# A change to a kernel

A Trainium2 kernel in Tile. Each change is traced through the code before it is run; then its result is given, and at the end why.

## The inputs

From the reference program:

~~~python
D_MODEL = 1024
BATCH = 1
SEQ = 256
DEPTH = 1
HEAD_DIM = 64
GRID_W = 64
NA_HEADS = 8
NA_WIN_ROWS = 8
NA_WIN_COLS = 16
NA_QCOL_BLOCK = 16
NA_KCOL_BLOCK = NA_QCOL_BLOCK + NA_WIN_COLS
DIL_CONFIGS = ((128, 1), (512, 4), (2048, 16))
DIL_HEADS_PER_GROUP = 4
DIL_N_GROUPS = len(DIL_CONFIGS)
DIL_QBLOCK = 64
ROT_DIM = HEAD_DIM // 4
ROPE_THETA = 500000.0
NA_WIDTH = NA_HEADS * HEAD_DIM
DIL_WIDTH = DIL_N_GROUPS * DIL_HEADS_PER_GROUP * HEAD_DIM
DIL_OUT_WIDTH = DIL_HEADS_PER_GROUP * HEAD_DIM
IN_WIDTH = 3 * NA_WIDTH + 3 * DIL_WIDTH + 2 * D_MODEL
PEER_HEADS = 8
PEER_NKEYS = 128
PEER_NEXPERTS = PEER_NKEYS * PEER_NKEYS
PEER_QDIM = 256
PEER_TOPK = 16
PEER_CHUNK = 256
PLE_DIM = 256
RMS_EPS = 1e-6
CHUNK = 64
Q_BLOCK = 128
MIX_WIDTH = D_MODEL
POOL_WIDTH = MIX_WIDTH // 2
POOL_WINDOWS = (2, 4, 8, 16)
POOL_GROUPS = len(POOL_WINDOWS)
POOL_GROUP_DIM = POOL_WIDTH // POOL_GROUPS
ATTN_WIDTH = MIX_WIDTH - POOL_WIDTH
DIFF_HEAD_DIM = 64
D_FF = 2816
EPS = 1e-6
def setup_inputs(seed=0):
    out = dict(first_inputs(seed))
    for name, value in second_inputs(seed + 1).items():
        if name != "x":
            out[name + "_2"] = value
    return out
def setup_inputs(seed=0):
    import zlib
    import numpy as np
    out = dict(_drawn_inputs(seed))
    spreads = {}
    factors = {'qk_norm_na': 3.072,
     'qk_norm_dil': 3.832,
     'norm_ple': 5.058,
     'lambda_q1_2': 2.919,
     'conv_b_2': 5.147,
     'pool_scale_2': 2.752,
     'attn_norm_g_2': 3.005,
     'norm_ffn_g_2': 3.534}
    for name, (base, spread) in spreads.items():
        noise = np.random.default_rng([zlib.crc32(name.encode()), seed]).standard_normal(out[name].shape)
        drawn = base * np.exp(spread * noise) if base else spread * noise
        out[name] = jnp.asarray(drawn.astype(out[name].dtype))
    for name, factor in factors.items():
        out[name] = (out[name] * factor).astype(out[name].dtype)
    return out
~~~

## The kernel

This version passes the check below. Parts that the changes do not touch are left out, as marked.

~~~python
from contextlib import ExitStack, contextmanager
import numpy as np
import concourse.bass as bass
import concourse.tile as tile
from concourse import mybir
from concourse._compat import with_exitstack
F32 = mybir.dt.float32
F32R = mybir.dt.float32r
F16 = mybir.dt.float16
BF = mybir.dt.bfloat16
I32 = mybir.dt.int32
U32 = mybir.dt.uint32
AF = mybir.ActivationFunctionType
OP = mybir.AluOpType
AX = mybir.AxisListType
PSUM = bass.MemoryType.PSUM
P = 128
S = 256
D = 1024
KD = D // P
EPS = 1e-6
NEG = -1.0e30
NKEY = 128
TOPK = 16
NROUTE = 48
NFIRST = 112
TAIL = 2
LJ = 1
TPLE = 3
TMIX = 3
RP = 2
PA = 2
PB = 2
PC = 0
PD = 1
PE_ = 2
PF = 1
# ... lines 38 to 41 left out
DP = 1
ROWAT = 1
DSQ = ((0, 0),)
EARLY = 4
HOOK = 3
ROW2 = 2
KORDER = (0, 2, 1, 3, 4, 6, 5, 7)
WARM = 8
QSTEP = 2
USTEP = 1
STEPS = (2, 1, 2)
WIDTH = (3, 6)
MIX_ORDER = (4, 5, 6, 0, 1, 2, 3, 7)
GSCALE = 16384.0
NPAIR = 22
G_MIX, G_FFN, G_PLE, G_MIX2, G_FFN2 = 0, 8, 16, 24, 32
QK_NA, QK_DIL, P_SCALE, A_GAIN, CONV_W, CONV_B = 40, 42, 44, 48, 52, 184
N_SMALL = 228
C_ID, C_BONE, C_INVF = 0, 128, 256
N_CONST = 257
ROW = [TOPK // (r + 1) for r in range(TOPK)]
OFF = [sum(ROW[:r]) for r in range(TOPK)]
NCAND = sum(ROW)
class HL:
    def __init__(self, hi, lo):
        self.hi, self.lo = hi, lo
    def __getitem__(self, i):
        return HL(self.hi[i], self.lo[i])
class Stream:
    def __init__(self, ctx, tc, nc, units, raw_bufs=4, part_bufs=3):
        self.tc, self.nc, self.units = tc, nc, units
        self.raw_bufs, self.ahead = raw_bufs, part_bufs - 1
        self.raw_pool = ctx.enter_context(tc.tile_pool(name="wraw", bufs=raw_bufs))
        self.part_pools = [ctx.enter_context(tc.tile_pool(name="wpart", bufs=part_bufs))]
        self.raw, self.part = {}, {}
        self.product = None
        self.loaded = self.split_to = self.used = 0
    def extend(self, ctx, bufs):
        self.part_pools.append(ctx.enter_context(self.tc.tile_pool(name="wpart2", bufs=bufs)))
        self.ahead += bufs
    def pieces(self, i, w):
        return [slice(0, w)] if i else [slice(0, w // 2), slice(w // 2, w)]
    def load(self, n):
        while self.loaded < min(n, len(self.units)):
            src = self.units[self.loaded]
            w = src.shape[1]
            r = self.raw_pool.tile([P, 1024], F32, name="wr", tag="wr")
            for c in self.pieces(self.loaded, w):
                self.nc.sync.dma_start(r[:, c], src[:, c])
            self.raw[self.loaded] = (r, w)
            self.loaded += 1
    def split(self, n):
        while self.split_to < min(n, len(self.units)):
            i = self.split_to
            self.load(i + 1)
            r, w = self.raw.pop(i)
            pool = self.part_pools[i % len(self.part_pools)]
            hi = pool.tile([P, 1024], F32R, name="wh", tag="wh")
            lo = pool.tile([P, 1024], F32R, name="wl", tag="wl")
            for c in self.pieces(i, w):
                self.last = [self.nc.scalar.activation(hi[:, c], r[:, c], AF.Copy).ins,
                             self.nc.vector.tensor_tensor(lo[:, c], r[:, c], hi[:, c].bitcast(F32), op=OP.subtract).ins]
            self.part[i] = HL(hi, lo)
            self.split_to += 1
            self.load(self.split_to + self.raw_bufs)
    @contextmanager
    def first(self):
        with ExitStack() as order:
            for e in self.last + ([] if self.product is None else [self.product]):
                order.enter_context(self.tc.issue_after(e))
            yield
    def get(self, ahead=None):
        i = self.used
        self.split(i + 1 + (self.ahead if ahead is None else ahead))
        self.used += 1
        return self.part.pop(i)
class Background:
    def __init__(self, stream):
        self.stream = stream
        self.jobs = []
        self.width = 1
    def add(self, gen):
        self.jobs.append(gen)
    def step(self, n=1):
        for _ in range(n):
            done = []
            for job in self.jobs[:self.width]:
                try:
                    with self.stream.first():
                        next(job)
                except StopIteration:
                    done.append(job)
            self.jobs = [j for j in self.jobs if j not in done]
    def drain(self):
        while self.jobs:
            self.step()
class Order:
    def __init__(self, tc, nc):
        self.tc, self.nc = tc, nc
        self.engines = [e.engine for e in (nc.tensor, nc.vector, nc.scalar)]
        self.start = self.stop = None
        self.last = {}
    def edge(self, after, before):
        info = mybir.DependencyInfo(mybir.DependencyClass.NoSync, mybir.DependencyReason.DATA)
        self.tc.add_manual_dep(after, before.name, info, reason="order")
    def in_turn(self, ins):
        for i, j in zip(ins, ins[1:]):
            self.edge(j.ins, i.ins)
    def begin(self):
        self.close()
        self.start, self.last = len(self.nc.cur_bb.bb.instructions), {}
    def end(self):
        if self.start is None:
            return
        for i in self.nc.cur_bb.bb.instructions[self.start:]:
            if i.engine in self.engines:
                if i.engine in self.last:
                    self.edge(i, self.last[i.engine])
                self.last[i.engine] = i
        self.start, self.stop = None, len(self.nc.cur_bb.bb.instructions)
    def close(self):
        if self.stop is None:
            return
        for i in self.nc.cur_bb.bb.instructions[self.stop:]:
            if i.engine in self.last and i.engine in self.engines[1:]:
                self.edge(i, self.last[i.engine])
        self.stop = None
def pause(n):
    for _ in range(n):
        yield
def run(gen):
    for _ in gen:
        pass
@with_exitstack
def block_kernel(ctx, tc, nc, a, out, dbg=None):
    TT, TS, STT, ACT = nc.vector.tensor_tensor, nc.vector.tensor_scalar, nc.vector.scalar_tensor_tensor, nc.scalar.activation
    MM = nc.tensor.matmul
    def debug(name, ap):
        if dbg is not None and name in dbg:
            nc.sync.dma_start(dbg[name], ap)
    cst = ctx.enter_context(tc.tile_pool(name="cst", bufs=1))
    keep = ctx.enter_context(tc.tile_pool(name="keep", bufs=1))
    pmm = ctx.enter_context(tc.tile_pool(name="pmm", bufs=2, space=PSUM))
    ptr = ctx.enter_context(tc.tile_pool(name="ptr", bufs=2, space=PSUM))
    def even(pool, shape, name, dtype=F32, bufs=None):
        t = pool.tile([P, 512 // (4 if dtype in (F32, U32) else 2)], dtype, name=name, **({} if bufs is None else {"bufs": bufs}))
        n = int(np.prod(shape))
        v = t[:, :n]
        if len(shape) > 1:
            v = v.rearrange("p (a b) -> p a b", a=shape[0])
        return v
    x = keep.tile([P, 2, D], F32, name="x")
    def load_x(n):
        for t in range(2):
            c = slice(n * 512, (n + 1) * 512)
            nc.sync.dma_start(x[:, t, c], a["x"][t][:, c])
    ident = cst.tile([P, P], F32, name="ident")
    nc.scalar.dma_start(ident, a["con"][:, :P])
    load_x(0)
    small = cst.tile([P, N_SMALL], F32, name="small")
    nc.scalar.dma_start(small, a["small"])
    nc.scalar.preload_act_table_set("natural_log_exp_and_others")
    eps = cst.tile([P, 1], F32, name="eps")
    nc.vector.memset(eps, EPS)
    ones = cst.tile([P, P], F32, name="ones")
    nc.vector.memset(ones, 1.0)
    p = ptr.tile([P, P], F32, name="warm", tag="mm")
    for i in range(WARM):
        nc.tensor.matmul(p, lhsT=ones, rhs=ones, start=True, stop=True)
    mhalf = cst.tile([P, 2], F32, name="mhalf")
    nc.vector.memset(mhalf, -0.5)
    identb = cst.tile([P, P], BF, name="identb")
    nc.vector.tensor_copy(identb, ident)
    sums = cst.tile([P, 8], F32, name="sums")
    cst.tile([P, 32], F32, name="room")
# ... lines 217 to 234 left out
    for g in range(NPAIR):
        units += [a["w_up"][g], a["w_up"][NPAIR + g]]
        if g > 2:
            units.append(a["w_down"][g - 3])
    units += [a["w_down"][g] for g in range(NPAIR - 3, NPAIR)]
    st = Stream(ctx, tc, nc, units, raw_bufs=4, part_bufs=3)
    st.load(1)
    load_x(1)
    st.load(4)
    bg = Background(st)
    order = Order(tc, nc)
    hT = HL(keep.tile([P, KD, S], F32R, name="h_hi"), keep.tile([P, KD, S], F32R, name="h_lo"))
    def mm3(o, l, r, start, stop):
        MM(o, lhsT=l.hi, rhs=r.hi, start=start, stop=False)
        MM(o, lhsT=l.hi, rhs=r.lo, start=False, stop=False)
        st.product = MM(o, lhsT=l.lo, rhs=r.hi, start=False, stop=stop).ins
    def split(dst, src):
        ins = ACT(dst.hi, src, AF.Copy)
        TT(dst.lo, src, dst.hi.bitcast(F32), op=OP.subtract)
        return ins
    def even_odd(ap):
        return ap.rearrange("p (t n) -> p n t", t=2)
    def in_order(ap):
        return ap.rearrange("p (n t) -> p n t", t=2)
    def rms_rstd(pool, small_pool=None):
        if small_pool is not None or isinstance(pool, type):
            own = small_pool or pool
            ss, rstd = own.tile([P, 2, 2], F32, name="ss"), own.tile([P, 2], F32, name="rstd")
        else:
            ss, rstd = even(pool, (2, 2), "ss"), even(pool, (2,), "rstd")
        for n in range(2):
            for t in range(2):
                junk = pool.tile([P, 512], BF, name=f"junk{int((n, t) in DSQ)}", bufs=1)
                c = slice(n * 512, (n + 1) * 512)
                if (n, t) in DSQ:
                    STT(junk, x[:, t, c], 1.0 / D, x[:, t, c], op0=OP.mult, op1=OP.mult, accum_out=ss[:, n, t:t + 1])
                else:
                    ACT(junk, x[:, t, c], AF.Square, scale=1.0 / 32, accum_out=ss[:, n, t:t + 1])
        STT(ss[:, 0, :], ss[:, 0, :], EPS, ss[:, 1, :], op0=OP.add, op1=OP.add)
        order.end()
        nc.gpsimd.tensor_tensor(rstd, ss[:, 0, :], mhalf, op=OP.pow)
        return rstd
    class Norm:
        def __init__(self, g0, ordered=False, second=None):
            self.g0, self.ordered, self.tiles, self.second = g0, ordered, {}, second
        def transposes(self, t, n):
            for k2 in (2 * n, 2 * n + 1):
                if k2 not in self.tiles:
                    if self.second is None and k2 >= 2:
                        p = pacc.tile([P, 512], F32, name=f"acc{2 * (k2 - 2)}")
                    else:
                        p = (ptr if k2 < 2 else self.second).tile([P, 512], F32, name="tr", tag="mm")
                    self.tiles[k2] = p.rearrange("p (j s) -> p j s", j=2)
                for j in range(2):
                    k = 2 * k2 + j
                    nc.tensor.transpose(self.tiles[k2][:, j, t * P:(t + 1) * P], x[:, t, k * P:(k + 1) * P], ident)
        def evacuate(self, n, part=slice(0, 4)):
            for k in KORDER[4 * n:4 * n + 4][part]:
                g = small[:, self.g0 + k:self.g0 + k + 1]
                src, dst = self.tiles[k // 2][:, k % 2, :], hT[:, k, :]
                if self.ordered:
                    src, dst = even_odd(src), HL(in_order(dst.hi), in_order(dst.lo))
                ACT(dst.hi, src, AF.Identity, scale=g)
                STT(dst.lo, src, g, dst.hi.bitcast(F32), op0=OP.mult, op1=OP.subtract)
        def rest(self):
            self.transposes(1, 1)
            self.evacuate(1)
    def token_row(pool, rstd, ordered=False):
        dg = pool.tile([P, 2, P], F32, name="dg", bufs=1)
        for t in range(2):
            TS(dg[:, t, :], ident, rstd[:, t:t + 1], None, op0=OP.mult)
        p = ptr.tile([P, S], F32, name="row", tag="mm")
        MM(p, lhsT=ones, rhs=dg, start=True, stop=True)
        row = pool.tile([P, S], F32, name="row", bufs=1)
        if ordered:
            ACT(in_order(row), even_odd(p), AF.Copy)
        else:
            ACT(row, p, AF.Copy)
        return row
    def rescale(pool, row, dst, bufs=2):
        for k in range(0, KD, 2):
            r = pool.tile([P, 2, S], F32, name="rsc", bufs=bufs)
            TT(r, hT.hi[:, k:k + 2, :].bitcast(F32), hT.lo[:, k:k + 2, :].bitcast(F32), op=OP.add)
            TT(r, r, row[:, None, :].to_broadcast([P, 2, S]), op=OP.mult)
            split(dst[:, k:k + 2, :], r)
            yield
    def feature_unit(o, w, rhs, half=None):
        for i, k in enumerate(KORDER):
            if i == HOOK and half is not None:
                half()
            mm3(o, w[:, k * P:(k + 1) * P], rhs[:, k, :], i == 0, i == KD - 1)
    def new_acc():
        return [pacc.tile([P, 512], F32, name=f"acc{i}") for i in range(4)]
    def token_unit(acc, w, lhs, k, first, last):
        for t in range(2):
            for n in range(2):
                mm3(acc[2 * t + n], lhs[:, k, t * P:(t + 1) * P], w[:, n * 512:(n + 1) * 512], first, last)
    def finish(acc, lhs_k, add, norm=None, tokens_first=False):
        if norm is not None:
            order.begin()
        ws = [st.get(len(lhs_k) - 1 - i) for i in range(len(lhs_k))]
        quarters = [(t, n) for t in range(2) for n in range(2)] if tokens_first else [(t, n) for n in range(2) for t in range(2)]
        for b, (t, n) in enumerate(quarters):
            for i, w in enumerate(ws):
                l, k = lhs_k[i]
                mm3(acc[2 * t + n], l[:, k, t * P:(t + 1) * P], w[:, n * 512:(n + 1) * 512], False, i == len(ws) - 1)
            add(t, n)
            if len(st.part_pools) > 1:
                st.split(st.used + max(1, b))
            elif b in (1, 3):
                st.split(st.used + b // 2 + 1)
            if norm is not None and b:
                if b == 3:
                    norm.evacuate(0, slice(EARLY, 4))
                norm.transposes(*quarters[b - 1])
                if b == 2:
                    norm.evacuate(0, slice(0, EARLY))
    def token_stage(acc, lhs, ks, add, norm, then={}, tail=None):
        tail = tail or TAIL
        for i, k in enumerate(ks[:-tail]):
            token_unit(acc, st.get(0 if i in then and not i else None), lhs, k, i == 0, False)
            if i in then:
                then[i]()
        finish(acc, [(lhs, k) for k in ks[-tail:]], add, norm)
    def add_to_x(acc):
        def add(t, n):
            c = slice(n * 512, (n + 1) * 512)
            TT(x[:, t, c], x[:, t, c], acc[2 * t + n], op=OP.add)
        return add
    with ExitStack() as ph:
        big = ph.enter_context(tc.tile_pool(name="b1", bufs=1))
        norm = Norm(G_MIX, second=ptr)
        for n in range(2):
            for t in range(2):
                if (t, n) != (1, 1):
                    norm.transposes(t, n)
            if n == 0:
                norm.evacuate(0)
        bones = big.tile([P, P], F32R, name="bones")
        rot = big.tile([P, 2, S], F32, name="rot")
        nc.sync.dma_start(rot, a["rot"])
        mask = big.tile([P, 2, 512], BF, name="mask")
        with tc.tile_pool(name="mraw", bufs=1) as nr:
            mraw = nr.tile([P, 1024], F32, name="mraw")
            nc.sync.dma_start(mraw, a["dil_mask"])
            nc.vector.tensor_copy(mask.rearrange("p a b -> p (a b)"), mraw)
            raw = nr.tile([P, P], F32, name="bones_raw")
            nc.sync.dma_start(raw, a["con"][:, C_BONE:C_BONE + P])
            ACT(bones, raw, AF.Copy)
        tiny = ph.enter_context(tc.tile_pool(name="t1", bufs=2))
        tiny.tile([P, 24], F32, name="room")
        wk = ph.enter_context(tc.tile_pool(name="w1", bufs=2))
        qkd = big.tile([P, 2, 6, S], F32, name="qkd")
        qka = big.tile([P, 2, 4, S], F32, name="qka")
        vv = big.tile([P, 2, 1280], F32, name="vv")
        gates = big.tile([P, 16, S], F32, name="gates")
        o_na = HL(big.tile([P, 4, S], F32R, name="ona_h"), big.tile([P, 4, S], F32R, name="ona_l"))
        o_dil = HL(big.tile([P, 2, S], F32R, name="odil_h"), big.tile([P, 2, S], F32R, name="odil_l"))
        banks = ExitStack()
        psc = banks.enter_context(tc.tile_pool(name="psc", bufs=2, space=PSUM))
        def head_norm(raw, sq, dst, g0, rope):
            ss = ptr.tile([P, 2, S], F32, name="tr", tag="mm")
            MM(ss, lhsT=bones, rhs=sq.hi, start=True, stop=False)
            MM(ss, lhsT=bones, rhs=sq.lo, start=False, stop=True)
            yield
            rs = wk.tile([P, 2, S], F32, name="rs")
            ACT(rs, ss, AF.Ln, scale=1.0 / 64, bias=eps)
            ACT(rs, rs, AF.Exp, scale=-0.5)
            qn = wk.tile([P, 2, S], F32, name="qn") if rope else dst
            for w in range(2):
                STT(qn[:, w, :], raw[:, w, :], small[:, g0 + w:g0 + w + 1], rs[:, w, :], op0=OP.mult, op1=OP.mult)
            yield
            if rope:
                r2 = wk.tile([P, 2, S], F32, name="r2")
                nc.vector.stream_shuffle(r2, qn, [i + 8 if i < 8 else i - 8 if i < 16 else i for i in range(32)])
                TT(qn, qn, rot[:, 0:1, :].to_broadcast([P, 2, S]), op=OP.mult)
                TT(r2, r2, rot[:, 1:2, :].to_broadcast([P, 2, S]), op=OP.mult)
                TT(dst, qn, r2, op=OP.add)
        def scores():
            return psc.tile([P, 1024], F32, name="sc")
        def dilated(cj):
            yield from pause(PA)
            both = [scores() for _ in range(2)]
            ins = []
            for qt in range(2):
                for sc in both:
                    ins.append(MM(sc[:, qt * 512:(qt + 1) * 512], lhsT=identb, rhs=mask[:, qt, :], start=True, stop=False))
            for qt in range(2):
                q = slice(qt * P, (qt + 1) * P)
                for g in range(3):
                    for h, sc in enumerate(both):
                        row = slice(64 * h, 64 * h + 64)
                        o = sc[:, qt * 512:(qt + 1) * 512]
                        o, keys = (o[:, :S], slice(0, S)) if g == 0 else (o[:, (g + 1) * P:(g + 2) * P], q)
                        ins.append(MM(o, lhsT=qkd[row, 0, 2 * g + cj, q], rhs=qkd[row, 1, 2 * g + cj, keys], start=False, stop=g == 2))
            order.in_turn(ins)
            yield
            rest = [dilated_rest(2 * cj + h, sc) for h, sc in enumerate(both)]
            for job in rest:
                bg.add(job)
                next(job)
        def dilated_rest(j, sc):
            po, cj = 64 * (j % 2), j // 2
            row = slice(po, po + 64)
            mx = tiny.tile([P, 8], F32, name="mx")
            nc.vector.tensor_reduce(mx[:, 0:2], sc.rearrange("p (a b) -> p a b", a=2), axis=AX.X, op=OP.max)
            TS(mx[:, 2:4], mx[:, 0:2], -0.125, None, op0=OP.mult)
            pr = wk.tile([P, 2, 512], F32, name="pr", tag="pr")
            for qt in range(2):
                ACT(pr[:, qt, :], sc[:, qt * 512:(qt + 1) * 512], AF.Exp, scale=0.125, bias=mx[:, 2 + qt:3 + qt], accum_out=mx[:, 4 + qt:5 + qt])
            nc.vector.reciprocal(mx[:, 6:8], mx[:, 4:6])
            for qt in range(2):
                TS(pr[:, qt, :], pr[:, qt, :], mx[:, 6 + qt:7 + qt], None, op0=OP.mult)
            yield from pause(1 + PB)
            pT = wk.tile([P, 4, S], F32, name="pT", tag="pT")
            for qt in range(2):
                p = ptr.tile([P, 4, P], F32, name="tr", tag="mm")
                for i in range(4):
                    nc.tensor.transpose(p[:, i, :], pr[:, qt, i * P:(i + 1) * P], ident)
                yield
                ACT(pT[:, :, qt * P:(qt + 1) * P], p, AF.Copy)
            yield from pause(PC)
            pv = ptr.tile([P, S], F32, name="pv", tag="mm")
            c = 512 + j * 64
            for kt in range(2):
                MM(pv[row, :], lhsT=vv[:, kt, c:c + 64], rhs=pT[:, kt, :], start=kt == 0, stop=False)
            for g in (1, 2):
                for t in range(2):
                    q = slice(t * P, (t + 1) * P)
                    MM(pv[row, q], lhsT=vv[:, t, c + g * S:c + g * S + 64], rhs=pT[:, g + 1, q], start=False, stop=g == 2 and t == 1)
            yield
            split(HL(o_dil.hi[row, cj, :], o_dil.lo[row, cj, :]), pv[row, :])
        def neighbourhood(hp):
            bias = wk.tile([P, 4, S], F32, name="pr", tag="pr")
            nc.sync.dma_start(bias, a["na_bias"][hp])
            yield
            yield from pause(PD)
            sc = scores()
            ins = []
            for qt in range(2):
                for hh in range(2):
                    i, po = 2 * hh + qt, 64 * hh
                    ins.append(MM(sc[:, i * S:(i + 1) * S], lhsT=qka[po:po + 64, 0, hp, qt * P:(qt + 1) * P],
                                  rhs=qka[po:po + 64, 1, hp, :], start=True, stop=True))
            order.in_turn(ins)
            yield
            pr = bias.rearrange("p a b -> p (a b)")
            STT(pr, sc, 0.125, pr, op0=OP.mult, op1=OP.add)
            mx = tiny.tile([P, 12], F32, name="mxn")
            nc.vector.tensor_reduce(mx[:, 0:4], pr.rearrange("p (a b) -> p a b", a=4), axis=AX.X, op=OP.max, negate=True)
            for i in range(4):
                ACT(pr[:, i * S:(i + 1) * S], pr[:, i * S:(i + 1) * S], AF.Exp, bias=mx[:, i:i + 1], accum_out=mx[:, 4 + i:5 + i])
            nc.vector.reciprocal(mx[:, 8:12], mx[:, 4:8])
            for i in range(4):
                TS(pr[:, i * S:(i + 1) * S], pr[:, i * S:(i + 1) * S], mx[:, 8 + i:9 + i], None, op0=OP.mult)
            yield from pause(1 + PE_)
            pT = wk.tile([P, 2, 2, S], F32, name="pTn", tag="pT")
            for hh in range(2):
                for qt in range(2):
                    p = ptr.tile([P, 2, P], F32, name="trn", tag="mm")
                    for kt in range(2):
                        c = (2 * hh + qt) * S + kt * P
                        nc.tensor.transpose(p[:, kt, :], pr[:, c:c + P], ident)
                    yield
                    ACT(pT[:, hh, :, qt * P:(qt + 1) * P], p, AF.Copy)
            yield from pause(PF)
            pv = ptr.tile([P, S], F32, name="pvn", tag="mm")
            for hh in range(2):
                for kt in range(2):
                    c = (2 * hp + hh) * 64
                    MM(pv[64 * hh:64 * hh + 64, :], lhsT=vv[:, kt, c:c + 64], rhs=pT[:, hh, kt, :], start=kt == 0, stop=kt == 1)
            yield
            neighbourhood.last = split(o_na[:, hp, :], pv)
        hP = mT = HL(big.tile([P, KD, S], F32R, name="hp_h"), big.tile([P, KD, S], F32R, name="hp_l"))
        for i, (c, n) in enumerate(((512, 512), (1024, 256), (0, 512))):
            ps = scores()
            per = 1024 // n
            for kk in range(KD // per):
                w = st.get(None if i or kk else 0)
                for kw in range(per):
                    k, cw = per * kk + kw, slice(kw * n, (kw + 1) * n)
                    for t in range(2):
                        mm3(ps[:, t * 512:t * 512 + n], hT[:, k, t * P:(t + 1) * P], w[:, cw], k == 0, k == 7)
                if i == 0 and kk == 0:
                    norm.rest()
                if i == 0 and kk == 1:
                    rstd = rms_rstd(wk, tiny)
            for t in range(2):
                ACT(vv[:, t, c:c + n], ps[:, t * 512:t * 512 + n], AF.Identity, scale=rstd[:, t:t + 1])
            if i == 0:
                run(rescale(wk, token_row(wk, rstd), hP))
        def heads(raw, sq, dst, g0, rope, jobs):
            yield from head_norm(raw, sq, dst, g0, rope)
            for job in jobs:
                bg.add(job)
        bg.width = WIDTH[0]
        late = ()
        for i in range(10):
            ps = pmm.tile([P, 2, S], F32, name="mm", tag="mm")
            for j in range(2):
                feature_unit(ps[:, j, :], st.get(), hP)
                if j == LJ:
                    run(late)
                bg.step(STEPS[0])
            raw = wk.tile([P, 2, S], F32, name="raw", bufs=3)
            ACT(raw, ps, AF.Copy)
            sf = wk.tile([P, 2, S], F32, name="sf")
            ACT(sf, ps, AF.Square)
            sq = HL(wk.tile([P, 2, S], F32R, name="sq_h"), wk.tile([P, 2, S], F32R, name="sq_l"))
            split(sq, sf)
            if i < 6:
                cj, g = divmod(i, 3)
                jobs = [dilated(cj)] if g == 2 else []
                late = heads(raw, sq, qkd[:, :, 2 * g + cj, :], QK_DIL, True, jobs)
            else:
                late = heads(raw, sq, qka[:, :, i - 6, :], QK_NA, False, [neighbourhood(i - 6)])
        for i in range(8):
            ps = pmm.tile([P, 2, S], F32, name="mm", tag="mm")
            for j in range(2):
                feature_unit(ps[:, j, :], st.get(), hP)
                if i == 0 and j == LJ:
                    run(late)
                bg.step(STEPS[1])
            ACT(gates[:, 2 * i:2 * i + 2, :], ps, AF.Copy)
        bg.drain()
        banks.close()
        banks = ExitStack()
        pacc = banks.enter_context(tc.tile_pool(name="pacc", bufs=1, space=PSUM))
        with tc.issue_after(neighbourhood.last.ins):
            for i in range(4):
                ACT(gates[:, i::4, :], gates[:, i::4, :], AF.Sigmoid)
        def branch(c):
            w = st.get()
            ps = pmm.tile([P, 2, S], F32, name="mm", tag="mm")
            for k in range(4):
                mm3(ps[:, 0, :], w[:, k * P:(k + 1) * P], o_na[:, k, :], k == 0, k == 3)
            for k in range(2):
                mm3(ps[:, 1, :], w[:, (4 + k) * P:(5 + k) * P], o_dil[:, k, :], k == 0, k == 1)
            m = wk.tile([P, 2, S], F32, name="mg")
            TT(m, ps, gates[:, c::8, :], op=OP.mult)
            ms = wk.tile([P, S], F32, name="ms")
            TT(ms, m[:, 0, :], m[:, 1, :], op=OP.add)
            split(mT[:, c, :], ms)
        acc = new_acc()
        for k in range(TAIL):
            branch(k)
        for k in range(KD - TAIL):
            branch(k + TAIL)
            token_unit(acc, st.get(), mT, k, k == 0, False)
        norm = Norm(G_FFN)
        finish(acc, [(mT, k) for k in range(KD - TAIL, KD)], add_to_x(acc), norm)
        debug("x1", x)
    with ExitStack() as ph:
        big = ph.enter_context(tc.tile_pool(name="b2", bufs=1))
        wk = ph.enter_context(tc.tile_pool(name="w2", bufs=2))
        G = big.tile([P, NFIRST, S], F32, name="G")
        sel = big.tile([P, S // 4, 4, 4], F16, name="sel")
        iota2 = big.tile([P, NKEY, 2], F16, name="iota2")
# ... lines 593 to 595 left out
        def scratch(n, shape=None, dtype=F32):
            v = work[:, used[0]:used[0] + n]
            used[0] += n
            if dtype != F32:
                v = v.bitcast(dtype)
            if shape is not None:
                names = "abcd"[:len(shape)]
                v = v.rearrange(f"p ({' '.join(names)}) -> p {' '.join(names)}", **dict(zip(names, shape)))
            return v
        class Scratch:
            @staticmethod
            def tile(shape, dtype, name, bufs=1):
                return scratch(int(np.prod(shape[1:])) // (2 if dtype == BF else 1), tuple(shape[1:]) if len(shape) > 2 else None, dtype)
# ... lines 609 to 617 left out
        sc = scratch(128, (8, TOPK))
# ... lines 619 to 629 left out
        def top16(src, vals, idx):
            nc.vector.max(vals[:, 0:8], src)
            nc.vector.max_index(idx[:, 0:8], vals[:, 0:8], src)
            nc.vector.match_replace(src, vals[:, 0:8], src, -3.0e38)
            nc.vector.max(vals[:, 8:16], src)
            nc.vector.max_index(idx[:, 8:16], vals[:, 8:16], src)
        def lists(i):
            for t in range(2):
                for j in range(2):
                    yield
                    top16(sS[t][:, 2 * i + j, :], vs[t][:, i, j, :], ixs[t][:, i, j, :])
        def scores(i):
            p = ptr.tile([P, 2, 2, NKEY], F32, name="trs", tag="mm")
            for t in range(2):
                for j in range(2):
                    MM(p[:, t, j, :], lhsT=qT[:, 2 * i + j, t * P:(t + 1) * P], rhs=kT[:, j, :], start=True, stop=True)
            for t in range(2):
                ACT(sS[t][:, 2 * i:2 * i + 2, :], p[:, t], AF.Identity, scale=rstd[:, t:t + 1])
            bg.add(lists(i))
        normed = ExitStack()
        hp = normed.enter_context(tc.tile_pool(name="hp", bufs=1))
        hP = HL(hp.tile([P, KD, S], F32R, name="hp_h"), hp.tile([P, KD, S], F32R, name="hp_l"))
        bg.width = 1
        for i in range(8):
            ps = pmm.tile([P, 2, S], F32, name="mm", tag="mm")
# ... lines 655 to 671 left out
        def tree(m, out):
            for n in (8, 4, 2):
                TT(m[:, :, :n], m[:, :, :n], m[:, :, n:2 * n], op=OP.add)
            TT(out, m[:, :, 0], m[:, :, 1], op=OP.add)
        def routing(t):
# ... lines 677 to 717 left out
            p = ptr.tile([P, 2, P], F16, name="tri", tag="mm")
            for i in range(2):
                nc.tensor.transpose(p[:, i, :], ids[:, i].rearrange("p k h -> p (k h)"), identh)
            pg = ptr.tile([P, P], F32, name="trr", tag="mm")
# ... lines 722 to 729 left out
        def gate_group(g, n):
            sl = slice(4 * g, 4 * g + 4)
            o = wk.tile([P, 4, 2, NKEY, 2], F16, name="onehot", tag="act")
# ... lines 733 to 737 left out
            p = ptr.tile([P, 4, NKEY], F32, name="trg", tag="mm")
# ... lines 739 to 748 left out
        def slot(i):
            return G[:, i, :] if i < NFIRST else G2[:, i - NFIRST, :]
        done = 0
        for i in range(NKEY):
            ps = pacc.tile([P, 512], F32, name=f"acc{i % 6 - 2}") if i % 6 > 1 else pmm.tile([P, 512], F32, name="mm", tag="mm")
# ... lines 754 to 762 left out
            if i == 7:
                normed.close()
                G2 = ph.enter_context(tc.tile_pool(name="G2", bufs=1)).tile([P, NKEY - NFIRST, S], F32, name="G2")
            n = 4 * done
            if n:
                ge = wk.tile([P, S], F32, name="ge")
# ... lines 769 to 781 left out
        held = []
        for i in range(NKEY):
            if i % 2 == 0:
                av = wk.tile([P, 2, 2, S], F32R, name="av", tag="act")
# ... lines 786 to 791 left out
        norm = Norm(G_PLE, second=pmm)
# ... lines 793 to 796 left out
    tab = tables.enter_context(tc.tile_pool(name="tables", bufs=1))
    trig = tab.tile([P, 2, S], F32, name="trig")
# ... lines 799 to 802 left out
    band = tab.tile([P, 4, 2, S], F32, name="band")
    pw = tab.tile([P, 4, P], F32, name="pw")
    def make_tables():
        invf = even(tab, (1,), "invf")
        nc.sync.dma_start(invf, a["con"][:, C_INVF:])
        posi = tab.tile([P, S], I32, name="posi")
        nc.sync.dma_start(posi, a["positions"].partition_broadcast(P))
        ang = tab.tile([P, S], F32, name="ang")
        nc.vector.tensor_copy(ang, posi)
        TS(ang, ang, invf, None, op0=OP.mult)
        rnd = tab.tile([P, S], F32, name="rnd")
        TS(rnd, ang, float(np.float32(1.0 / (2.0 * np.pi))), None, op0=OP.mult)
        TS(rnd, rnd, 12582912.0, None, op0=OP.add)
        TS(rnd, rnd, -12582912.0, None, op0=OP.add)
        rest = 2.0 * np.pi
# ... lines 818 to 821 left out
        wrap = tab.tile([P, S], F32, name="wrap")
# ... lines 823 to 829 left out
        lamr = tab.tile([P, 4, 64], F32, name="lamr")
# ... lines 831 to 837 left out
        cm = tab.tile([P, P], F32, name="cm")
# ... lines 839 to 844 left out
    with ExitStack() as ph:
        big = ph.enter_context(tc.tile_pool(name="b3", bufs=1))
        wk = ph.enter_context(tc.tile_pool(name="w3", bufs=2))
        pp = big.tile([P, 4, 512], F32, name="pp")
        def embed():
            praw = big.tile([P, 2, S], F32, name="praw")
            nc.sync.dma_start(praw, a["p"])
            pT = HL(big.tile([P, 2, S], F32R, name="p_h"), big.tile([P, 2, S], F32R, name="p_l"))
            split(pT, praw)
            wp = [st.get(1), st.get(1)]
            for i in range(4):
                t, n = divmod(i, 2)
                ps = pmm.tile([P, 512], F32, name="pp", tag="mm")
                for k in range(2):
                    mm3(ps, pT[:, k, t * P:(t + 1) * P], wp[k][:, n * 512:(n + 1) * 512], k == 0, k == 1)
                ACT(pp[:, i, :], ps, AF.Copy)
        acc = new_acc()
        sg = big.tile([P, 4, 512], F32, name="sg")
        rstd = None
        def begin():
            nonlocal rstd
            order.end()
            norm.rest()
            rstd = rms_rstd(wk)
            make_tables()
        def add(t, n):
            i, c = 2 * t + n, slice(n * 512, (n + 1) * 512)
            ACT(sg[:, i, :], acc[i], AF.Sigmoid, scale=rstd[:, t:t + 1])
            TT(sg[:, i, :], sg[:, i, :], pp[:, i, :], op=OP.mult)
            TT(x[:, t, c], x[:, t, c], sg[:, i, :], op=OP.add)
# ... lines 875 to 877 left out
    with ExitStack() as ph:
        big = ph.enter_context(tc.tile_pool(name="b4", bufs=1))
        wk = ph.enter_context(tc.tile_pool(name="w4", bufs=2))
        qk = big.tile([P, 2, 4, S], F32, name="qk")
        vp = big.tile([P, 2, 2, 512], F32, name="vp")
        mix = HL(big.tile([P, KD, S], F32R, name="mx_h"), big.tile([P, KD, S], F32R, name="mx_l"))
        def rope(raw, dst):
            r2 = wk.tile([P, 2, S], F32, name="r2")
            nc.vector.stream_shuffle(r2, raw, [i ^ 16 for i in range(32)])
            r1 = wk.tile([P, 2, S], F32, name="r1")
            TT(r1, raw, trig[:, 0:1, :].to_broadcast([P, 2, S]), op=OP.mult)
            TT(r2, r2, trig[:, 1:2, :].to_broadcast([P, 2, S]), op=OP.mult)
            TT(dst, r1, r2, op=OP.add)
        def differential(h):
            yield from pause(D0)
            base = psc.tile([P, 2, 512], F32, name="sc")
# ... lines 894 to 906 left out
            for qt in range(2):
# ... lines 908 to 912 left out
                pr = wk.tile([P, 2, e], F32, name=f"prd{qt}")
# ... lines 914 to 921 left out
            p = ptr.tile([P, 3, P], F32, name="tra", tag="mm")
# ... lines 923 to 926 left out
            aT = wk.tile([P, 3, P], F32, name="aT")
            ACT(aT, p, AF.Copy)
            yield from pause(1 + D2)
            po_ = ptr.tile([P, 2, P], F32, name="tro", tag="mm")
# ... lines 931 to 936 left out
            on = wk.tile([P, 2, P], F32, name="on")
# ... lines 938 to 944 left out
            p = ptr.tile([P, S], F32, name="trx", tag="mm")
# ... lines 946 to 948 left out
            of = wk.tile([P, S], F32, name="of")
            TS(even_odd(of), in_order(p), small[:, A_GAIN + h:A_GAIN + h + 1], 1.0 - lam_init, op0=OP.mult, op1=OP.mult)
            split(mix[:, 4 + h, :], of)
        def pooling(g):
            p = ptr.tile([P, S], F32, name="trp", tag="mm")
# ... lines 954 to 956 left out
            dT = wk.tile([P, S], F32, name="dT")
            ACT(dT, p, AF.Copy)
            yield from pause(1 + DP)
            p = ptr.tile([P, S], F32, name="trq", tag="mm")
            MM(p, lhsT=pw[:, g, :], rhs=dT, start=True, stop=True)
            yield
            of = wk.tile([P, S], F32, name="of")
            TS(of, p, small[:, P_SCALE + g:P_SCALE + g + 1], None, op0=OP.mult)
            split(mix[:, g, :], of)
        def token_block(then={}):
            ps = pmm.tile([P, 2, S], F32, name="mm", tag="mm")
# ... lines 968 to 981 left out
        def to_values(which, c, ps):
            for t in range(2):
                ACT(vp[:, which, t, c * S:(c + 1) * S], ps[:, t, :], AF.Identity, scale=rstd[:, t:t + 1])
        def begin2():
            nonlocal rstd
            norm2.rest()
            rstd = rms_rstd(wk)
        def rows2():
            nonlocal rstd
            row = token_row(wk, rstd, True)
            p = ptr.tile([P, 2, P], F32, name="trr", tag="mm")
            for t in range(2):
                nc.tensor.transpose(p[:, t, :], row[:, t * P:(t + 1) * P], ident)
            rstd = even(wk, (2,), "rstdn")
            nc.vector.tensor_copy(rstd, p[:, :, 0])
            TT(trig, trig, row[:, None, :].to_broadcast([P, 2, S]), op=OP.mult)
        bg.width = WIDTH[1]
# ... lines 999 to 1001 left out
        psc = banks.enter_context(tc.tile_pool(name="psc", bufs=2, space=PSUM))
# ... lines 1003 to 1005 left out
        for h in range(4):
            ps = pmm.tile([P, 2, S], F32, name="mm", tag="mm")
# ... lines 1008 to 1010 left out
            raw = wk.tile([P, 2, S], F32, name="raw", bufs=3)
# ... lines 1012 to 1023 left out
        pacc = banks.enter_context(tc.tile_pool(name="pacc", bufs=1, space=PSUM))
        debug("mix", mix.hi.bitcast(F32))
        acc = new_acc()
        norm = Norm(G_FFN2, ordered=True)
        token_stage(acc, mix, MIX_ORDER, add_to_x(acc), norm, tail=TMIX)
        debug("x4", x)
    tables.close()
    with ExitStack() as ph:
        big = ph.enter_context(tc.tile_pool(name="b5", bufs=1))
        wk = ph.enter_context(tc.tile_pool(name="w5", bufs=2))
        fg = big.tile([P, D], F32, name="fg")
        nc.sync.dma_start(fg, a["final_g"].partition_broadcast(P))
        acc = new_acc()
        def up(j, g):
            ps = (ptr if j else pmm).tile([P, 1, S], F32, name="up", tag="mm")
            first = g == 0 and j == 0
            feature_unit(ps[:, 0, :], st.get(0 if first else None), hT, norm.rest if first else None)
            return ps[:, 0, :]
        def gated(g, pair):
            ys = []
            for j, ps in enumerate(pair):
                ct = j * NPAIR + g
                taps = [small[:, CONV_W + 3 * ct + i:CONV_W + 3 * ct + i + 1] for i in range(3)]
                u = wk.tile([P, S], F32, name=f"u{j}")
                TT(u, ps, row, op=OP.mult)
                y = wk.tile([P, S], F32, name=f"y{j}")
# ... lines 1050 to 1053 left out
            sl = wk.tile([P, S], F32, name="sl")
            ACT(sl, ys[0], AF.Silu)
            sm = wk.tile([P, S], F32, name="sm")
            TT(even_odd(sm), in_order(sl), in_order(ys[1]), op=OP.mult)
            f = HL(wk.tile([P, 1, S], F32R, name="f_h", bufs=4), wk.tile([P, 1, S], F32R, name="f_l", bufs=4))
# ... lines 1059 to 1076 left out
        held = [(f, 0) for f in fs[NPAIR - TAIL:]]
        order.close()
        ss = even(big, (2, 2), "ss_out")
        rstd = even(big, (2,), "rstd_out")
        ys = [wk.tile([P, D], F32, name="yo") for _ in range(2)]
        def add(t, n):
            add_to_x(acc)(t, n)
            c = slice(n * 512, (n + 1) * 512)
            junk = wk.tile([P, 512], BF, name="junk")
            ACT(junk, x[:, t, c], AF.Square, scale=1.0 / 32, accum_out=ss[:, t, n:n + 1])
            TT(ys[t][:, c], x[:, t, c], fg[:, c], op=OP.mult)
            if n == 0:
                return
            TS(ss[:, t, 0:1], ss[:, t, 0:1], ss[:, t, 1:2], EPS, op0=OP.add, op1=OP.add)
            nc.gpsimd.tensor_tensor(rstd[:, t:t + 1], ss[:, t, 0:1], mhalf[:, 0:1], op=OP.pow)
            for i in range(2) if t else ():
                TS(ys[i][:, :512], ys[i][:, :512], rstd[:, i:i + 1], None, op0=OP.mult)
                ACT(ys[i][:, 512:], ys[i][:, 512:], AF.Identity, scale=rstd[:, i:i + 1])
                for c in (slice(0, 512), slice(512, D)):
                    nc.sync.dma_start(out[i][:, c], ys[i][:, c])
        finish(acc, held, add, tokens_first=True)
        debug("x5", x)
    banks.close()
EVEN_ODD = np.concatenate([np.arange(0, S, 2), np.arange(1, S, 2)])
ROPE = np.tile(np.concatenate([np.arange(16) + o for o in (0, 32, 16, 48)]), 2)
def _cols(w):
    k, n = w.shape
    return w.reshape(k // P, P, n // P, P).transpose(2, 1, 0, 3).reshape(n // P, P, k)
def _blocks(w, c=S):
    n, k = w.shape[1], 1024 // c
    return w.reshape(KD // k, k, P, n // c, c).transpose(3, 0, 2, 1, 4).reshape(n // c * (KD // k), P, k * c)
def _per_partition(v):
    return np.asarray(v).reshape(-1, P).T
# ... lines 1110 to 1144 left out
    row, col = np.divmod(np.arange(S), 64)
# ... lines 1146 to 1166 left out
    rot = np.zeros((P, 2, S), np.float32)
# ... lines 1168 to 1180 left out
def kernel(**inputs):
    import concourse.bacc as bacc
    from concourse.bass_utils import run_bass_kernel_spmd
    arrays = _arrays(inputs)
    nc = bacc.Bacc("TRN2", target_bir_lowering=False, num_devices=1)
    a = {n: nc.dram_tensor(f"in_{n}_dram", v.shape, mybir.dt.from_np(v.dtype), kind="ExternalInput").ap() for n, v in arrays.items()}
    out = nc.dram_tensor("out_0_dram", (2, P, D), F32, kind="ExternalOutput").ap()
    with tile.TileContext(nc) as tc:
        block_kernel(tc, nc, a, out)
    r = run_bass_kernel_spmd(nc, [{f"in_{n}_dram": v for n, v in arrays.items()}], core_ids=[0])
    return r.results[0]["out_0_dram"].transpose(1, 0, 2).reshape(1, S, D)
~~~

## The check

Each version is built for the chip and then run in the instruction-level simulator with its race detector on. The run must end, and the outputs must be finite and agree with the reference within bounds. A version can fail by a data race, a semaphore race, a deadlock, NaN or inf, wrong values, a read of memory that it has not written, or a refusal by the build. The simulator fills memory that was never written with NaN and refuses most reads of bytes that still belong to an earlier tile. Tile gives a tile its slot at its first write; tiles of one tag take their slots in the order in which the code first writes them, while other ready work may be reordered; a deadlock over slots is found when the kernel is built. The race detector takes semaphore waits and drains, with what follows from them, as order. Queue order serves between TensorE's matmuls and transposes, except in the row-tile case below; on another engine it does not order a compute instruction's write after an earlier compute instruction's read, whatever the distance. It also counts as data races, when nothing orders them, two engines on one PSUM bank and 32-partition quadrant, reads included; two matmuls from different row tiles of one tiling mode into one bank and quadrant; and two Pool instructions in which different Q7 cores both read or both write the same 16 partitions, the cores being counted from each operand's start partition. A wait on an engine's compute instruction covers its earlier compute instructions. Most reads of SBUF or PSUM bytes last written under another tensor's name are refused, padding included.

## Change 1, to the kernel above

~~~diff
--- before.py
+++ after.py
@@ -29,7 +29,7 @@
 TPLE = 3
 TMIX = 3
 RP = 2
-PA = 2
+PA = 4
 PB = 2
 PC = 0
 PD = 1
@@ -47,6 +47,7 @@
 ROW2 = 2
 KORDER = (0, 2, 1, 3, 4, 6, 5, 7)
 WARM = 8
+FILL = 5
 QSTEP = 2
 USTEP = 1
 STEPS = (2, 1, 2)
@@ -80,7 +81,7 @@
         self.part_pools.append(ctx.enter_context(self.tc.tile_pool(name="wpart2", bufs=bufs)))
         self.ahead += bufs
     def pieces(self, i, w):
-        return [slice(0, w)] if i else [slice(0, w // 2), slice(w // 2, w)]
+        return [slice(0, w)] if i > 1 else [slice(0, w // 2), slice(w // 2, w)]
     def load(self, n):
         while self.loaded < min(n, len(self.units)):
             src = self.units[self.loaded]
@@ -238,7 +239,7 @@
             units.append(a["w_down"][g - 3])
     units += [a["w_down"][g] for g in range(NPAIR - 3, NPAIR)]
     st = Stream(ctx, tc, nc, units, raw_bufs=4, part_bufs=3)
-    st.load(1)
+    st.load(2)
     load_x(1)
     st.load(4)
     bg = Background(st)
@@ -277,6 +278,7 @@
     class Norm:
         def __init__(self, g0, ordered=False, second=None):
             self.g0, self.ordered, self.tiles, self.second = g0, ordered, {}, second
+            self.last = {}
         def transposes(self, t, n):
             for k2 in (2 * n, 2 * n + 1):
                 if k2 not in self.tiles:
@@ -287,7 +289,7 @@
                     self.tiles[k2] = p.rearrange("p (j s) -> p j s", j=2)
                 for j in range(2):
                     k = 2 * k2 + j
-                    nc.tensor.transpose(self.tiles[k2][:, j, t * P:(t + 1) * P], x[:, t, k * P:(k + 1) * P], ident)
+                    self.last[n] = nc.tensor.transpose(self.tiles[k2][:, j, t * P:(t + 1) * P], x[:, t, k * P:(k + 1) * P], ident)
         def evacuate(self, n, part=slice(0, 4)):
             for k in KORDER[4 * n:4 * n + 4][part]:
                 g = small[:, self.g0 + k:self.g0 + k + 1]
@@ -372,13 +374,12 @@
                 norm.evacuate(0)
         bones = big.tile([P, P], F32R, name="bones")
         rot = big.tile([P, 2, S], F32, name="rot")
-        nc.sync.dma_start(rot, a["rot"])
         mask = big.tile([P, 2, 512], BF, name="mask")
-        with tc.tile_pool(name="mraw", bufs=1) as nr:
-            mraw = nr.tile([P, 1024], F32, name="mraw")
+        def constants():
+            mraw, raw = gates[:, 0:4, :].rearrange("p a b -> p (a b)"), gates[:, 4, :P]
+            nc.sync.dma_start(rot, a["rot"])
             nc.sync.dma_start(mraw, a["dil_mask"])
             nc.vector.tensor_copy(mask.rearrange("p a b -> p (a b)"), mraw)
-            raw = nr.tile([P, P], F32, name="bones_raw")
             nc.sync.dma_start(raw, a["con"][:, C_BONE:C_BONE + P])
             ACT(bones, raw, AF.Copy)
         tiny = ph.enter_context(tc.tile_pool(name="t1", bufs=2))
@@ -392,6 +393,8 @@
         o_dil = HL(big.tile([P, 2, S], F32R, name="odil_h"), big.tile([P, 2, S], F32R, name="odil_l"))
         banks = ExitStack()
         psc = banks.enter_context(tc.tile_pool(name="psc", bufs=2, space=PSUM))
+        p = psc.tile([P, 1024], F32, name="sc")
+        order.in_turn([norm.last[0]] + [nc.tensor.matmul(p[:, :P], lhsT=ones, rhs=ones, start=True, stop=True) for _ in range(FILL)])
         def head_norm(raw, sq, dst, g0, rope):
             ss = ptr.tile([P, 2, S], F32, name="tr", tag="mm")
             MM(ss, lhsT=bones, rhs=sq.hi, start=True, stop=False)
@@ -429,41 +432,40 @@
                         ins.append(MM(o, lhsT=qkd[row, 0, 2 * g + cj, q], rhs=qkd[row, 1, 2 * g + cj, keys], start=False, stop=g == 2))
             order.in_turn(ins)
             yield
-            rest = [dilated_rest(2 * cj + h, sc) for h, sc in enumerate(both)]
-            for job in rest:
-                bg.add(job)
-                next(job)
-        def dilated_rest(j, sc):
-            po, cj = 64 * (j % 2), j // 2
-            row = slice(po, po + 64)
-            mx = tiny.tile([P, 8], F32, name="mx")
-            nc.vector.tensor_reduce(mx[:, 0:2], sc.rearrange("p (a b) -> p a b", a=2), axis=AX.X, op=OP.max)
-            TS(mx[:, 2:4], mx[:, 0:2], -0.125, None, op0=OP.mult)
-            pr = wk.tile([P, 2, 512], F32, name="pr", tag="pr")
-            for qt in range(2):
-                ACT(pr[:, qt, :], sc[:, qt * 512:(qt + 1) * 512], AF.Exp, scale=0.125, bias=mx[:, 2 + qt:3 + qt], accum_out=mx[:, 4 + qt:5 + qt])
-            nc.vector.reciprocal(mx[:, 6:8], mx[:, 4:6])
-            for qt in range(2):
-                TS(pr[:, qt, :], pr[:, qt, :], mx[:, 6 + qt:7 + qt], None, op0=OP.mult)
-            yield from pause(1 + PB)
-            pT = wk.tile([P, 4, S], F32, name="pT", tag="pT")
-            for qt in range(2):
-                p = ptr.tile([P, 4, P], F32, name="tr", tag="mm")
-                for i in range(4):
-                    nc.tensor.transpose(p[:, i, :], pr[:, qt, i * P:(i + 1) * P], ident)
+            prs = []
+            for sc in both:
+                mx = tiny.tile([P, 8], F32, name="mx")
+                nc.vector.tensor_reduce(mx[:, 0:2], sc.rearrange("p (a b) -> p a b", a=2), axis=AX.X, op=OP.max)
+                TS(mx[:, 2:4], mx[:, 0:2], -0.125, None, op0=OP.mult)
+                pr = wk.tile([P, 2, 512], F32, name="pr", tag="pr")
+                for qt in range(2):
+                    ACT(pr[:, qt, :], sc[:, qt * 512:(qt + 1) * 512], AF.Exp, scale=0.125, bias=mx[:, 2 + qt:3 + qt], accum_out=mx[:, 4 + qt:5 + qt])
+                nc.vector.reciprocal(mx[:, 6:8], mx[:, 4:6])
+                for qt in range(2):
+                    TS(pr[:, qt, :], pr[:, qt, :], mx[:, 6 + qt:7 + qt], None, op0=OP.mult)
+                prs.append(pr)
                 yield
-                ACT(pT[:, :, qt * P:(qt + 1) * P], p, AF.Copy)
-            yield from pause(PC)
+            yield from pause(PB)
+            pTs = []
+            for pr in prs:
+                pT = wk.tile([P, 4, S], F32, name="pT", tag="pT")
+                for qt in range(2):
+                    p = ptr.tile([P, 4, P], F32, name="tr", tag="mm")
+                    for i in range(4):
+                        nc.tensor.transpose(p[:, i, :], pr[:, qt, i * P:(i + 1) * P], ident)
+                    yield
+                    ACT(pT[:, :, qt * P:(qt + 1) * P], p, AF.Copy)
+                pTs.append(pT)
+            yield from pause(1 + PC)
             pv = ptr.tile([P, S], F32, name="pv", tag="mm")
-            c = 512 + j * 64
-            for kt in range(2):
-                MM(pv[row, :], lhsT=vv[:, kt, c:c + 64], rhs=pT[:, kt, :], start=kt == 0, stop=False)
-            for g in (1, 2):
-                for t in range(2):
-                    q = slice(t * P, (t + 1) * P)
-                    MM(pv[row, q], lhsT=vv[:, t, c + g * S:c + g * S + 64], rhs=pT[:, g + 1, q], start=False, stop=g == 2 and t == 1)
-            yield
-            split(HL(o_dil.hi[row, cj, :], o_dil.lo[row, cj, :]), pv[row, :])
+            ins = []
+            for i, (g, kt, q) in enumerate([(0, 0, slice(0, S)), (0, 1, slice(0, S))] + [(g, t, slice(t * P, (t + 1) * P)) for g in (1, 2) for t in range(2)]):
+                for h, pT in enumerate(pTs):
+                    c = 512 + (2 * cj + h) * 64 + g * S
+                    ins.append(MM(pv[64 * h:64 * h + 64, q], lhsT=vv[:, kt, c:c + 64], rhs=pT[:, g + 1 if g else kt, q], start=i == 0, stop=i == 5))
+            order.in_turn(ins)
+            yield
+            split(o_dil[:, cj, :], pv)
         def neighbourhood(hp):
             bias = wk.tile([P, 4, S], F32, name="pr", tag="pr")
             nc.sync.dma_start(bias, a["na_bias"][hp])
@@ -499,10 +501,12 @@
                     ACT(pT[:, hh, :, qt * P:(qt + 1) * P], p, AF.Copy)
             yield from pause(PF)
             pv = ptr.tile([P, S], F32, name="pvn", tag="mm")
-            for hh in range(2):
-                for kt in range(2):
+            ins = []
+            for kt in range(2):
+                for hh in range(2):
                     c = (2 * hp + hh) * 64
-                    MM(pv[64 * hh:64 * hh + 64, :], lhsT=vv[:, kt, c:c + 64], rhs=pT[:, hh, kt, :], start=kt == 0, stop=kt == 1)
+                    ins.append(MM(pv[64 * hh:64 * hh + 64, :], lhsT=vv[:, kt, c:c + 64], rhs=pT[:, hh, kt, :], start=kt == 0, stop=kt == 1))
+            order.in_turn(ins)
             yield
             neighbourhood.last = split(o_na[:, hp, :], pv)
         hP = mT = HL(big.tile([P, KD, S], F32R, name="hp_h"), big.tile([P, KD, S], F32R, name="hp_l"))
@@ -519,10 +523,12 @@
                     norm.rest()
                 if i == 0 and kk == 1:
                     rstd = rms_rstd(wk, tiny)
+                if i == 0 and kk == 2:
+                    constants()
+                if i == 1 and kk == 0:
+                    run(rescale(wk, token_row(wk, rstd), hP))
             for t in range(2):
                 ACT(vv[:, t, c:c + n], ps[:, t * 512:t * 512 + n], AF.Identity, scale=rstd[:, t:t + 1])
-            if i == 0:
-                run(rescale(wk, token_row(wk, rstd), hP))
         def heads(raw, sq, dst, g0, rope, jobs):
             yield from head_norm(raw, sq, dst, g0, rope)
             for job in jobs:
~~~

### Trace

1. The diff, hunk by hunk.
- `PA` 2 to 4: two more idle steps at the head of `dilated`.
- `FILL = 5`: new constant.
- `pieces`: unit 1 is now also loaded and split in halves (tags "wr", "wh", "wl").
- `st.load(2)` before `load_x(1)`: DMA issue order on the sync queue.
- `Norm.last`: records the last transpose per n.
- `constants()`: pool "mraw" removed; staging goes into `gates[:, 0:4, :]` and `gates[:, 4, :P]`; `rot` load moved.
- Five filler matmuls into a new `psc` tile named "sc", chained after `norm.last[0]`.
- `dilated_rest` merged into `dilated`: tags "mx", "pr", "pT", ptr "mm"; one `pv` for both heads.
- `neighbourhood`: `pv` matmuls interleaved by head.
- `constants()` called at i=0, kk=2; `rescale` moved to i=1, kk=0.

2. Stream. For unit 1, `load` and `split` both call `pieces(1, w)`, so both halves are written before they are read. `raw_bufs=4` and `st.load(4)` still hold four raw tiles. Nothing changes in the data.

3. `constants()`. `gates` is bound later in the enclosing scope but before the call. `mraw` is 4×256 = 1024 fp32, contiguous, the shape of the old tile; `raw` is [128,128]. DMAs write them under the name `gates` before `tensor_copy` and `ACT(bones, raw, AF.Copy)` read them. The later `ACT(gates[:, 2 * i:2 * i + 2, :], ps, AF.Copy)` overwrites rows 0 to 4 of a tracked tile, so Tile adds the write-after-read waits. The loop i=0 has n=512, per=2, kk=0..3, so kk=2 occurs. `bones`, `rot` and `mask` are first read in `head_norm` and `dilated`, traced later. The reads all have writers.

4. Filler. The tile takes one of the two "sc" slots (2 banks each). `start=True, stop=True` five times onto the same columns, full array, TensorE queue order. `norm.last[0]` is the t=1, n=0 transpose, traced earlier, so the edge points backward. The tile is never read; its release follows the last matmul. Values tiles i=0, 1, 2 then take the other slot, the filler's slot, and so on. Banks: pmm 2 + ptr 2 + psc 4 = 8, unchanged.

5. `rescale` move. It reads `hT`, complete after `norm.rest()` at kk=0, and `rstd` from kk=1. `token_row` takes a ptr slot after the norm tiles were evacuated. `hP` is first read in the ten-trip loop. Closed.

6. Merged `pv` in `dilated`. Does the second head's `start` wipe the first's bits? The Trainium skill, "PSUM — Partial Sum Buffer", says a first matmul clears the bank only on the quadrants it writes. h=0 writes partitions 0–63, h=1 64–127, so they are independent. i=0 covers columns 0–255 for each head; i=1..5 accumulate. Index: cj=1, h=1, g=2 gives c = 512+192+512 = 1216, ending at 1280, the width of `vv`. `pT[:, g + 1 if g else kt, q]` matches the old operands. All operands start at partition 0, so these are column tiles. `split(o_dil[:, cj, :], pv)` reads 128 written partitions. The `neighbourhood` interleave closes by the same rule.

7. Timing of jobs. Each `bg.step` advances up to three jobs. Number the steps globally: trip i of the ten-trip loop has steps 4i+1..4i+4, and `run(late)` at j=1 comes before steps 4i+3, 4i+4. `dilated(0)` is added before step 15, `dilated(1)` before 27, `neighbourhood(0)` before 31, (1) before 35, (2) before 39, (3) in the gates loop before step 42.

8. `dilated` by call number: 1–4 pause; 5 scores; 6 pr_A; 7 pr_B; 8–9 pause; 10 transposes A qt0; 11 copy (first write of pT_A), transposes A qt1; 12 copy, transposes B qt0; 13 copy (first write of pT_B), transposes B qt1; 14 copy, pause; 15 `pv` matmuls, reading pT_A and pT_B; 16 split. For `dilated(0)` this is steps 15–30, alone except for pauses of `dilated(1)`. For `dilated(1)` call m is step 26+m: scores 31, pr_A 32, pr_B 33, transposes 36–39, pT_A 37, pT_B 39, `pv` 41.

9. `neighbourhood(0)`, call m is step 30+m: 31 bias DMA (tag "pr"); 32 pause; 33 scores; 34 softmax; 35, 36 pause; 37 transposes (0,0); 38 copy (first write of pTn0), 39, 40 further; 41 last copy; 42 `pv`. `neighbourhood(1)`: bias DMA at 35, scores 37, softmax 38, transposes from 41. `neighbourhood(2)` waits for width until `dilated(1)` ends at 42.

10. Tag "pr", two slots. First-write order: bias0 (31), pr_A (32), pr_B (33), bias1 (35). Slots were free at 31 after `dilated(0)`'s transposes (step 27). pr_B needs bias0 or pr_A released. pr_A is released by its transposes, eight of them: four into ptr tile P36, four into P37. bias0 is released after neighbourhood's softmax and all four transpose groups, and the softmax needs an "sc" slot.

11. Tag "sc": both slots are held by `dilated(1)` from step 31. sc_A frees after pr_A's Exp, so the neighbourhood scores at 33 can run. Softmax0 can run. That is no cycle by itself.

12. ptr "mm", two slots, first-write order: P36 (A qt0), `ss` of late (before 35, earlier), P37 (A qt1), N37, P38 (B qt0), N38, P39 (B qt1), N39, N40, `pv` (41). P36 frees on the copy into pT_A, P37 likewise; pr_A is then released and pr_B may be written, provided queue edges allow. `stream.first()` only adds edges to Stream instructions and `st.product`, which do not depend on these jobs until `branch`; `gates` and `raw` evacuations do not wait on them. The scheduler can thus defer pr_B. bias1 then waits for bias0 or pr_B.

13. Tag "pT" ("pT" and "pTn" share it), two slots. First-write order: pT_A (37), pTn0 (38), pT_B (39). pT_B needs pT_A or pTn0 released. pT_A's last reader is the i=5 matmul into `pv`. `order.in_turn(ins)` chains that after the h=1 matmuls, which read pT_B. So pT_A cannot free before pT_B is written. Before the change, each head had its own `pv` and freed its pT alone.

14. Can pTn0 free instead? Its readers write `pvn` (42), a ptr "mm" tile first written after `pv` (41) in tag order. `pv`'s first write, i=0 h=0, needs pT_A and a ptr slot. But P38 and P39 free only on copies into pT_B, which has no slot. P38 takes one ptr slot, N38 passes through the other, P39 takes it. Both ptr slots are then held by tiles waiting for pT_B; N39 cannot be written, so pTn0 is never completed or read. Cycle: pT_B waits on pTn0, which waits on N39, which waits on P38/P39, which wait on pT_B. All lines involved are printed.

15. Weighing. Steps 2 to 6 close on their lines. Steps 13 and 14 give a slot cycle fixed by tag order alone, independent of schedule, and it is met at build, before any race or value fault. The forecast is a deadlock over the "pT" and ptr "mm" slots.

Verdict before the run: it deadlocks (chance of passing: 7 in 100).

### Result

The version deadlocked.

~~~text
DeadlockException: Deadlock detected!
Tile pT_1363 (needed by I-1423, InstActivation from kernel.py::457) is waiting for a slot of tag 'pT' (without tag= or offset=, a tile's tag is its name) of pool 'w1' (bufs=2); all of that tag's slots are held by pT_1302, pTn_1353.
Tile trn_1430 (needed by I-1431, InstMatmult from kernel.py::499) is waiting for a slot of tag 'mm' of pool 'ptr' (bufs=2); all of that tag's slots are held by tr_1364, tr_1424.
Tile pr_1582 (needed by I-1583, InstDMACopy from kernel.py::471) is waiting for a slot of tag 'pr' (without tag= or offset=, a tile's tag is its name) of pool 'w1' (bufs=2); all of that tag's slots are held by pr_1186, pr_1300.
Tile wh_2126 (needed by I-2128, InstActivation from kernel.py::103) is waiting for a slot of tag 'wh' (without tag= or offset=, a tile's tag is its name) of pool 'wpart' (bufs=3); all of that tag's slots are held by wh_2013, wh_2050, wh_2095.
Tile wr_2130 (needed by I-2131, InstDMACopy from kernel.py::91) is waiting for a slot of tag 'wr' (without tag= or offset=, a tile's tag is its name) of pool 'wraw' (bufs=4); all of that tag's slots are held by wr_1979, wr_2017, wr_2054, wr_2099.
If the tiles on a line above must be live at the same time, raise bufs= for their tag or give some of them another tag.
  line 1194, in kernel: with tile.TileContext(nc) as tc:
~~~

## Trying a fix

Steps 13 and 14 found it: `pT_1363` is pT_B, shut out by `pT_1302` (pT_A) and `pTn_1353`; `tr_1364` and `tr_1424` are P38 and P39, barring `trn_1430`. A third slot costs 4 KiB in a nearly full phase, so neighbourhood transposes must start later.

~~~diff
--- before.py
+++ after.py
@@ -34,5 +34,5 @@
 PC = 0
 PD = 1
-PE_ = 2
+PE_ = 5
 PF = 1
 D0 = 1
~~~

Neighbourhood(0) now first transposes at step 40 and first writes `pTn` at 41, behind the dilated `pv` of that step. One `ptr` slot holds its transpose, the other serves `pv`, whose matmuls free pT_A. `pr_B` still reuses pr_A's slot, and bias1 follows pr_B. SBUF is unchanged. The risk is a miscounted step or a race in the merged code that the deadlock hid; the counts close, so passing is likely. Chance of passing: 85 in 100.

The patched version passed the check.

The run confirms that `PE_ = 5` cures the fault for the check: the second `pT` is now first written before any `pTn`. It was not run on a chip. The whole change stays; given up is the overlap of `neighbourhood(0)`'s transposes with `dilated(1)`'s, and every neighbourhood job waits three steps longer. The order rests on step counts alone. No run tested `bufs=3` or any hunk alone, so no run shows the "must" of the try.

## Why change 1 failed

The rule is Tile's, as the check states it: a tile gets its slot at its first write, and tiles of one tag are first written in code order. The earlier kernel had one `pv` per head, so each `pT` was released without the other. It also first wrote both heads' `pT` of `dilated(1)` at step 34 and traced their `pv` at 35, before `pTn` at 38.

On a chip. The build stops while the instructions are being ordered, so no program exists and nothing reaches a chip.

The trace in hindsight. Steps 13 and 14 decided it, and they hold.

Step 12's ptr list omits the `ss` tile that `run(late)` writes before step 39; it does not change the cycle. The patched version keeps every hunk of change 1 and passed, which settles steps 2 to 6 for the check. The "pr" doubt of steps 10 to 12 was no fault of its own: the patched version keeps that tag's two slots and its order of first writes, and it passed.

To carry over. When two background jobs are merged so that one consumer needs two tiles of a `bufs=2` tag at once, count the steps and list that tag's first writes across all interleaved jobs. If another job's tile falls between the two, check whether it can be released without slots that are themselves waiting on the second tile.
